# A change to a kernel

A Trainium2 kernel in raw Bass. Each change is traced through the code before it is run; then its result is given, and at the end why.

## The inputs

From the reference program:

~~~python
D_MODEL = 1024
BATCH = 1
SEQ = 512
DEPTH = 1
HEAD_DIM = 64
MOBA_HEADS = 8
MOBA_BLOCK = 256
MOBA_TOPK = 3
SWA_Q_HEADS = 8
SWA_KV_HEADS = 2
SWA_WINDOW = 128
N_REL_BUCKETS = 32
REL_MAX_DISTANCE = 2048
D_FF = 4 * D_MODEL
Q_CHUNK = 128
NORM_EPS = 1e-6
MOBA_WIDTH = MOBA_HEADS * HEAD_DIM
SWA_Q_WIDTH = SWA_Q_HEADS * HEAD_DIM
SWA_KV_WIDTH = SWA_KV_HEADS * HEAD_DIM
N_ATTN_HEADS = MOBA_HEADS + SWA_Q_HEADS
IN_WIDTH = 3 * MOBA_WIDTH + SWA_Q_WIDTH + 2 * SWA_KV_WIDTH + 2 * D_MODEL
kernel_name = "hybrid_moba_swa_gated_block"
_drawn_inputs = setup_inputs
def setup_inputs(seed: int = 0) -> dict:
    key = jax.random.key(seed)
    ks = jax.random.split(key, 20)
    f32 = jnp.float32
    nrm = lambda k, shape, s: jax.random.normal(k, shape, f32) * s
    return {
        "x": nrm(ks[0], (BATCH, SEQ, D_MODEL), 1.0),
        "rel_bias": nrm(ks[1], (N_REL_BUCKETS, N_ATTN_HEADS), 0.5),
        "g_mix": 1.0 + nrm(ks[2], (DEPTH, D_MODEL), 0.02),
        "w_in": nrm(ks[3], (DEPTH, D_MODEL, IN_WIDTH), D_MODEL ** -0.5),
        "b_gate": nrm(ks[4], (DEPTH, 2 * D_MODEL), 0.02),
        "q_norm_a": 1.0 + nrm(ks[5], (DEPTH, HEAD_DIM), 0.02),
        "k_norm_a": 1.0 + nrm(ks[6], (DEPTH, HEAD_DIM), 0.02),
        "q_norm_b": 1.0 + nrm(ks[7], (DEPTH, HEAD_DIM), 0.02),
        "k_norm_b": 1.0 + nrm(ks[8], (DEPTH, HEAD_DIM), 0.02),
        "sinks": nrm(ks[9], (DEPTH, SWA_Q_HEADS), 0.5),
        "w_branch_a": nrm(ks[10], (DEPTH, MOBA_WIDTH, D_MODEL), MOBA_WIDTH ** -0.5),
        "w_branch_b": nrm(ks[11], (DEPTH, SWA_Q_WIDTH, D_MODEL), SWA_Q_WIDTH ** -0.5),
        "w_out": nrm(ks[12], (DEPTH, D_MODEL, D_MODEL), D_MODEL ** -0.5),
        "g_ffn": 1.0 + nrm(ks[13], (DEPTH, D_MODEL), 0.02),
        "w_ff1": nrm(ks[14], (DEPTH, D_MODEL, D_FF), D_MODEL ** -0.5),
        "w_ff2": nrm(ks[15], (DEPTH, D_FF, D_MODEL), D_FF ** -0.5),
    }
def setup_inputs(seed=0):
    import zlib
    import numpy as np
    out = dict(_drawn_inputs(seed))
    spreads = {}
    factors = {'g_mix': 8.0,
     'b_gate': 8.0,
     'q_norm_a': 8.0,
     'k_norm_a': 8.0,
     'q_norm_b': 8.0,
     'k_norm_b': 8.0,
     'sinks': 29.841,
     'g_ffn': 8.669}
    for name, (base, spread) in spreads.items():
        noise = np.random.default_rng([zlib.crc32(name.encode()), seed]).standard_normal(out[name].shape)
        drawn = base * np.exp(spread * noise) if base else spread * noise
        out[name] = __import__('jax').numpy.asarray(drawn.astype(out[name].dtype))
    for name, factor in factors.items():
        out[name] = (out[name] * factor).astype(out[name].dtype)
    return out
~~~

## The kernel

This version passes the check below. Parts that the changes do not touch are left out, as marked.

~~~python
import numpy as np
import concourse.bass as bass
from concourse import mybir
from contextlib import ExitStack
D, S, HD, DFF = 1024, 512, 64, 4096
P = 128
KT = D // P
QT = S // P
NBUCKET, MAXDIST, WINDOW = 32, 2048, 128
EPS = 1e-6
MASK = -1e30
NH = 16
N_QKV, N_GATE, N_BRANCH, N_OUT = 18, 16, 8, 8
G_GATE = N_QKV
G_BRANCH = G_GATE + N_GATE
G_OUT = G_BRANCH + N_BRANCH
G_FF = G_OUT + N_OUT
CHUNKS, TILES = 8, 4
# ... lines 19 to 24 left out
FIRST = 2
WARM_UP = 10
QKV_KIND = ["k", "q", "q", "v", "q", "v", "q", "v"] + ["k", "q"] * 4 + ["v"] * 2
QKV_TILE = [0, 1, 2, 0, 3, 1, 4, 2] + [5, 9, 6, 10, 7, 11, 8, 12] + [3, 4]
FIRST_A = 8
Y_B, Y_A = 1, 9
C_MIX, C_FFN, C_BGATE, C_NORM, C_SINK, N_PAR = 0, 8, 16, 32, 36, 44
T_A, T_B, N_TAB = 0, 640, 1024
B11, B12, B21, B22 = range(4)
PRODUCTS = 7
X_BANK, Z_BANK, Y_BANK = 0, 2, 4
BANK_OF = [X_BANK, Z_BANK, Y_BANK, X_BANK, Z_BANK, Y_BANK, Z_BANK]
READ_LAST = [3, 6, 5, 0, 1, 2, 4]
OPENS = (0, 1, 2)
SUM_OF = [None, 1, 3, 0, 3, 1, 2]
# ... lines 40 to 45 stand in the diff
    return C_NORM + (0 if slab < FIRST_A else 2) + (QKV_KIND[slab] == "q")
def build(nc, x_t, slabs, params, table, onehot, tab_dram, out):
    F32, R = mybir.dt.float32, mybir.dt.float32r
    ALU, ACT = mybir.AluOpType, mybir.ActivationFunctionType
    ctx = ExitStack()
    with ctx:
        def sb(name, shape, dt):
            return ctx.enter_context(nc.sbuf_tensor(name, shape, dt))
        def two(name, shape):
            at = nc.sbuf_base
            first = sb(name, shape, R)
            return first, nc.alloc_sbuf_tensor_at(name + "_again", shape, F32, offset=at)
        def sem(name):
            return ctx.enter_context(nc.semaphore(name))
        w_raw = sb("w_raw", [P, RAW, D], F32)
        w_hi, w_lo = sb("w_hi", [P, WS, D], R), sb("w_lo", [P, WS, D], R)
        x_hi, x_hi_again = two("x_hi", [P, KT, S])
        x_lo, x_lo_again = two("x_lo", [P, KT, S])
        qk_hi, qk_hi_again = two("qk_hi", [P, 13, S])
# ... lines 65 to 79 left out
        bank = [ctx.enter_context(nc.psum_tensor(f"bank{i}", [P, 512], F32)) for i in range(8)]
# ... lines 81 to 97 left out
        raw_b = [flat(bias_m[:, 0:2, :]), flat(bias_m[:, 2:4, :]),
                 flat(qk_hi_again[:, 8:10, :]), flat(qk_hi_again[:, 10:12, :])]
        t_1, t_2 = flat(qk_lo_again[:, 8:10, :]), flat(qk_lo_again[:, 10:12, :])
# ... lines 101 to 112 left out
        sums = [[store[:, 8 + 2 * (m + 2 * (j // 2)) + j % 2, :] for m in range(2)] for j in range(4)]
# ... lines 114 to 122 left out
        out_stored = sem("out_stored")
# ... lines 124 to 154 left out
        relu_ready, u_ready, s_ready = sem("relu_ready"), sem("u_ready"), sem("s_ready")
        u_hi_ready, u_lo_ready = sem("u_hi_ready"), sem("u_lo_ready")
        b_arrived = [sem(f"b_arrived{i}") for i in range(4)]
# ... lines 158 to 164 stand in the diff
        def v_count(slab):
            return sum(kind == "v" for kind in QKV_KIND[:slab])
        def read(g):
            return g - N_QKV + 1
        def acc(g):
            return bank[(0, 1, 2, 6, 7)[g % 5]]
        def is_v(g):
            return QKV_KIND[g] == "v"
# ... lines 173 to 175 left out
        HEADS = [slice(0, HD), slice(HD, P)]
# ... lines 177 to 181 left out
        def reversed_tiles(i, qt):
            k0, nk = key_tiles(i, qt)
            return slice(P * k0, P * (k0 + nk))
        def scores_at(i, e, qt):
            at = S // 2 if (qt % 2 == 0 if i < 8 else qt == 0) else 0
            return bank[3 + e][:, at:at + P * key_tiles(i, qt)[1]]
# ... lines 188 to 197 left out
        def branch_banks(n):
            return (bank[3], bank[1]) if n % 2 else (bank[0], bank[4])
        def y_bank(e):
            return bank[2] if e else bank[7]
# ... lines 202 to 208 stand in the diff
            return c * (2 * PRODUCTS) + (2 * PRODUCTS + 2 * k + m + 1)
        def freed_count(k, c):
            return product_count(FREED_BY[k], 1, c) - (2 * PRODUCTS if FREED_BY[k] >= k else 0)
        def sum_at(k, m):
# ... lines 213 to 218 stand in the diff
        def load_first(engine, g):
            engine.dma_start(w_raw[:, g, 0:FIRST * P], slabs[g][:, 0:FIRST * P]).then_inc(first_arrived[g], 16)
        def load_rest(engine, g):
# ... lines 222 to 224 left out
        def _(sp):
            def load_slab(g):
                if g >= RAW:
                    if g < RAW + 2:
                        sp.wait_ge(first_ready, g - RAW + 1)
                        sp.wait_ge(rest_ready, g - RAW + 1)
                    else:
                        sp.wait_ge(w_lo_ready, g - RAW)
                sp.dma_start(w_raw[:, g % RAW, :], slabs[g]).then_inc(arrived[g % RAW], 16)
            def load_bias(i):
                if i >= 4:
                    sp.wait_ge(max_ready, 8 * (i // 2 - 1))
                else:
                    sp.wait_ge(tab_stored, 16)
                at, n = (T_B, 2 * P) if i < 8 else (T_A, S)
# ... lines 240 to 250 left out
            def slab_of(c, g):
                if isinstance(c, int):
                    return slabs[c * TILES + g]
                at = sp.snap(c * TILES + g)
                return slabs[bass.ds(at, 1)].rearrange("a p n -> (a p) n")
            for g in range(2, G_FF + AHEAD):
                if g == 16:
                    sp.wait_ge(tab_copied, 2)
                    sp.dma_start(tab_dram, tab).then_inc(tab_stored, 16)
# ... lines 260 to 265 left out
                if G_BRANCH + 6 <= g < G_OUT + 6:
                    n = g - G_BRANCH - 6
                    sp.wait_ge(acc_read, read(G_BRANCH + n))
                    sp.dma_start(store[:, n, :], x_t[n]).then_inc(x2_arrived[n], 16)
                if G_OUT + 5 <= g < G_OUT + 9:
                    if g == G_OUT + 5:
                        sp.wait_ge(max_ready, 2 * STEPS)
                        sp.wait_ge(slab_done, G_OUT)
                    b = (B11, B12, B22, B21)[g - G_OUT - 5]
                    load_down(b, slabs[G_DOWN + b])
                load_slab(g)
            def load_up(j, c):
# ... lines 278 to 301 stand in the diff
            pool.wait_ge(ident_ready, 1)
            pool.affine_select(out=ident[:, :], in_=ident[:, :], compare_op=ALU.not_equal, fill=1.0,
                               base=0, pattern=[[-1, P]], channel_multiplier=1).then_inc(ident_ready, 1)
            def split_lo(g, count, lots=1):
                pool.wait_ge(w_hi_ready, count)
                pool.tensor_tensor(w_lo[:, g % WS, :], w_raw[:, g % RAW, :],
                                   w_hi[:, g % WS, :].bitcast(F32), ALU.subtract).then_inc(w_lo_ready, lots)
            def qk_split_lo(g):
                t, n = QKV_TILE[g], qk_count(g)
                pool.wait_ge(qk_hi_ready, n + 1)
                pool.tensor_tensor(qk_lo[:, t, :], pre[n % 2], qk_hi[:, t, :].bitcast(F32),
                                   ALU.subtract).then_inc(qk_lo_ready, 1)
            def normalise(step):
                for u, i, e, qt in units(step):
                    n = P * key_tiles(i, qt)[1]
                    pool.wait_ge(rec_ready, step + 1)
                    pool.tensor_scalar(probs[:, u % 4, 0:n], probs[:, u % 4, 0:n], rec[:, u % 8:u % 8 + 1], 1.0,
                                       ALU.mult, ALU.mult).then_inc(probs_ready, 1)
# ... lines 320 to 338 left out
            for g in range(LATE + 2, G_FF + 3):
                split_lo(g, g + 3)
            def up_lo(j, c):
                split_lo(G_FF + j, c * TILES + (G_FF + j + 3))
            def down_lo(k, c):
                pool.wait_ge(unit_hi_ready, unit_count(k, c))
                pool.tensor_tensor(unit_lo[SLOT[k]], unit_from[k], unit_hi[SLOT[k]].bitcast(F32),
                                   ALU.subtract).then_inc(b_lo_ready, 1)
# ... lines 347 to 354 stand in the diff
                chunk_lows(c)
            chunk_lows(CHUNKS - 1, True)
        @block.scalar
        def _(act):
            def split_hi(g, c=0):
                act.wait_ge(arrived[g % RAW], 16 * (g // RAW + 1) + c * (16 * TILES // RAW))
                if g >= WS:
                    act.wait_ge(slab_done, c * TILES + (g - WS + 1))
                act.activation(w_hi[:, g % WS, :], w_raw[:, g % RAW, :], ACT.Copy).then_inc(w_hi_ready, 1)
            def hi_part(g, part, loaded):
                act.wait_ge(loaded, 16)
                act.activation(w_hi[:, g, part], w_raw[:, g, part], ACT.Copy).then_inc(w_hi_ready, 1)
# ... lines 367 to 370 left out
            for k in range(KT):
                if k == 1:
                    hi_part(0, slice(0, FIRST * P), first_arrived[0])
# ... lines 374 to 408 left out
            def qkv_root(g):
                n = qk_count(g)
                act.wait_ge(ss_read, n + 1)
                if n >= 2:
                    act.wait_ge(fix_ready, 2 * (n - 1))
                power(root[n % 2], root_sq[n % 2], mean_sq[n % 2], root_ready, 3 * n + 3)
            split_hi(3)
            qkv_square(0)
            qkv_square(1)
            for g in range(2, N_QKV):
                split_hi(g + 2)
                if not is_v(g):
                    qkv_square(g)
                if g == 2:
                    act.wait_ge(ms_ready, 1)
                    power(r_root, r_root_sq, r_inv_sq, r_root_ready, 3)
                    qkv_root(0)
                    qkv_root(1)
# ... lines 427 to 437 stand in the diff
                    n = P * key_tiles(i, qt)[1]
                    if i < 8:
# ... lines 440 to 449 left out
            def probs_t_hi(step):
                for u, i, e, qt in units(step):
                    keys = reversed_tiles(i, qt)
                    act.wait_ge(pt_done, u + 1)
                    act.activation(pt_hi[:, slot(u), keys], bank[5 + e][:, keys], ACT.Copy).then_inc(pt_hi_ready, 1)
# ... lines 455 to 469 left out
            for step in range(STEPS + 2):
# ... lines 471 to 475 left out
                if step >= 2 and step % 2 == 0:
                    split_hi(G_GATE + 2 + (step - 2) // 2)
# ... lines 478 to 487 left out
            for n in range(N_BRANCH):
                split_hi(G_BRANCH + n + 2)
# ... lines 490 to 492 left out
                act.activation(x_hi[:, n, :], tmp_a, ACT.Copy).then_inc(m_hi_ready, 1)
            def x1_rows_copy(n):
                act.wait_ge(x1t_done, n + 1)
# ... lines 496 to 505 stand in the diff
                act.wait_ge(slab_done, c * TILES + (G_FF + j + 1))
                act.activation(u_raw[:, j % TILES, :], bank[7 - j % 2][:, :], ACT.Relu).then_inc(relu_ready, 1)
            def square(j, c):
                act.wait_ge(relu_ready, c * TILES + (j + 1))
                u = u_raw[:, j % TILES, :]
                act.activation(u, u, ACT.Square).then_inc(u_ready, 1)
            def down_hi(k, c):
                if k in T_UNITS:
                    act.wait_ge(t_ready, c * 4 + {1: 2, 2: 1, 4: 3, 6: 4}[k])
                else:
                    act.wait_ge(b_arrived[{0: B11, 3: B21, 5: B22}[k]], c * 16 + 16)
                act.wait_ge(product_done, freed_count(k, c))
                act.activation(unit_hi[SLOT[k]], unit_from[k], ACT.Copy).then_inc(unit_hi_ready, 1)
            def u_part_hi(k, c):
                if k in (1, 2, 4, 5):
                    act.wait_ge(s_ready, c * 4 + {4: 1, 2: 2, 1: 3, 5: 4}[k])
                else:
                    act.wait_ge(u_ready, c * TILES + (3 if k == 0 else 4))
                act.activation(halves(x_hi[:, k, :]), u_from[k], ACT.Copy).then_inc(u_hi_ready, 1)
# ... lines 525 to 531 stand in the diff
                relu(1, c)
                split_hi(G_FF + 3, c)
                square(1, c)
                if first:
                    act.wait_ge(x1_rows_ready, KT)
                    mean_squares(0)
# ... lines 538 to 545 stand in the diff
                if first:
                    mean_squares(2)
                    mean_squares(3)
                relu(3, c)
# ... lines 550 to 565 stand in the diff
            x1_rows_copy(KT - 1)
# ... lines 567 to 573 stand in the diff
            for a in range(2):
                for b in range(2):
                    last = dve.memset(head_ones[HD * a:HD * (a + 1), HD * b:HD * (b + 1)].bitcast(F32),
                                      1.0 / HD if a == b else 0.0)
            last.then_inc(const_ready, 1)
            dve.memset(tabw[NBUCKET:NBUCKET + 1, :], MASK).then_inc(const_ready, 1)
            dve.wait_ge(par_arrived, 16)
            for a in (1, 3):
                col = par[:, C_NORM + a:C_NORM + a + 1]
                dve.tensor_scalar(col, col, HD ** -0.5, None, ALU.mult).then_inc(par_ready, 1)
            sinks = par[:, C_SINK:C_SINK + 8]
            dve.tensor_scalar(sinks, sinks, -1.0, None, ALU.mult).then_inc(par_ready, 1)
            def split_first(g):
                part = slice(0, FIRST * P)
                dve.wait_ge(w_hi_ready, 2 * g + 1)
                dve.tensor_tensor(w_lo[:, g, part], w_raw[:, g, part], w_hi[:, g, part].bitcast(F32),
                                  ALU.subtract).then_inc(first_ready, 1)
            def split_rest(g):
                part = slice(FIRST * P, D)
# ... lines 593 to 636 left out
            def qk_norm(g):
                n = qk_count(g)
                dve.wait_ge(root_ready, 3 * n + 3)
                if n:
                    dve.wait_ge(pre_ready, n)
                refine(fix, root[n % 2], root_sq[n % 2], mean_sq[n % 2], fix_ready, 2 * n + 2)
                dve.wait_ge(fix_ready, 2 * n + 2)
                if n >= 2:
                    dve.wait_ge(qk_lo_ready, n - 1)
                dve.wait_ge(par_ready, 2)
                c = norm_column(g)
                to = pre[n % 2][:, ::-1] if QKV_KIND[g] == "k" else pre[n % 2]
                dve.scalar_tensor_tensor(out=to, in0=acc(g)[:, :], scalar=par[:, c:c + 1],
                                         in1=fix, op0=ALU.mult, op1=ALU.mult).then_inc(pre_ready, 1)
# ... lines 651 to 657 left out
            def v_split_lo(g):
                t = QKV_TILE[g]
                dve.wait_ge(v_hi_ready, v_count(g) + 1)
                dve.tensor_tensor(v_parts[:, t, :, 1::2, :],
                                  bank[5][:, :].rearrange("p (t e d) -> p t e d", t=QT, e=2),
                                  v_parts[:, t, :, 0::2, :].bitcast(F32),
                                  ALU.subtract).then_inc(v_lo_ready, 1)
            def table_half(h):
                dve.wait_ge(tab_done, h + 1)
                dve.tensor_copy(tab[:, S * h:S * h + S], bank[5][0:NH, :]).then_inc(tab_copied, 1)
# ... lines 668 to 672 left out
            for g in range(2, N_QKV):
                if g in (10, 11):
                    table_half(g - 10)
                if not is_v(g):
                    qk_split_squares(g)
                else:
                    v_scale(g)
                if g == 2:
                    dve.wait_ge(r_root_ready, 3)
# ... lines 682 to 690 stand in the diff
            def scores_max(u, i, e, qt):
                n = P * key_tiles(i, qt)[1]
                step = u // 2
# ... lines 694 to 698 left out
                dve.tensor_tensor_reduce(
                    out=probs[:, u % 4, 0:n], in0=scores_at(i, e, qt), in1=bias_m[:, i % 4, 0:n],
                    scale=-1.0, scalar=par[:, C_SINK + i:C_SINK + i + 1] if i < 8 else 3e38,
                    op0=ALU.add, op1=ALU.min, accum_out=neg[:, u % 8:u % 8 + 1]).then_inc(max_ready, 1)
# ... lines 703 to 743 left out
            for n in range(N_BRANCH):
# ... lines 745 to 751 left out
                dve.tensor_tensor(tmp_b, branch_banks(n)[0][:, :], store[:, 8 + n, :],
                                  ALU.mult).then_inc(acc_read, 1)
                if g + 2 == LATE:
                    dve.wait_ge(w_hi_ready, LATE + 3)
                    dve.wait_ge(w_lo_ready, LATE - 1)
                    dve.tensor_tensor(w_lo[:, LATE % WS, :], w_raw[:, LATE % RAW, :],
                                      w_hi[:, LATE % WS, :].bitcast(F32), ALU.subtract).then_inc(w_lo_ready, 1)
                dve.wait_ge(part_ready, n + 1)
                dve.wait_ge(acc_read, read(g))
                dve.tensor_tensor(tmp_a, tmp_a, tmp_b, ALU.add).then_inc(m_ready, 1)
                dve.wait_ge(m_hi_ready, n + 1)
                dve.tensor_tensor(x_lo[:, n, :], tmp_a, x_hi[:, n, :].bitcast(F32),
                                  ALU.subtract).then_inc(m_lo_ready, 1)
            for n in range(N_OUT):
                g = G_OUT + n
                dve.wait_ge(slab_done, g + 1)
                dve.wait_ge(x2_arrived[n], 16)
                dve.tensor_tensor(store[:, n, :], bank[5 + n % 2][:, :], store[:, n, :],
                                  ALU.add).then_inc(acc_read, 1)
                dve.wait_ge(x1_hi_ready, n + 1)
                dve.scalar_tensor_tensor(out=qk_lo[:, n, :], in0=store[:, n, :],
# ... lines 773 to 790 stand in the diff
                                  ALU.subtract).then_inc(t_lo_ready, 1)
            def u_part_lo(k, c):
                dve.wait_ge(u_hi_ready, u_count(k, c))
                dve.tensor_tensor(halves(x_lo[:, k, :]), u_from[k], halves(x_hi[:, k, :]).bitcast(F32),
                                  ALU.subtract).then_inc(u_lo_ready, 1)
            def u_sums_even(c):
                dve.wait_ge(u_ready, c * TILES + 3)
# ... lines 798 to 810 stand in the diff
                to = sums[j][m]
                dve.scalar_tensor_tensor(out=to, in0=product, scalar=factor(j, m), in1=to,
                                         op0=ALU.mult, op1=ALU.add).then_inc(ready, 1)
            def add_product(k, m, c):
                dve.wait_ge(product_done, product_count(k, m, c))
                if k == 4:
                    dve.wait_ge(sum_read, product_count(2, m, c))
                out_ = bank[BANK_OF[k] + m][:, :]
                if k == 0:
# ... lines 820 to 827 stand in the diff
                            down_lo(4, c)
                        if (k, m) == (3, 0):
                            down_lo(6, c)
            dve.memset(flat(pt_lo_again[:, 2:4, :]), 0.0).then_inc(sum_read, 2 * PRODUCTS)
            weight_sums(0)
            u_sums_even(0)
            u_sums(0)
            dve.wait_ge(ms2_ready, QT)
            dve.tensor_scalar(r2, ms2, 1.0 / D, EPS, ALU.mult, ALU.add).then_inc(r2_ready, 1)
            dve.wait_ge(r2_ready, 1)
# ... lines 838 to 856 stand in the diff
            for m in range(2):
                dve.wait_ge(product_done, product_count(0, m, c))
                out_ = bank[X_BANK + m][:, :]
                scaled(1, m, out_, rest_sum_ready)
                scaled(3, m, out_, rest_sum_ready)
                scaled(2, m, out_, sum_read)
            def last_products(k, m, ready):
                dve.wait_ge(product_done, product_count(k, m, c))
                scaled(SUM_OF[k], m, bank[BANK_OF[k] + m][:, :], ready)
            dve.wait_ge(rest_sum_ready, 10)
            last_products(1, 0, sum_read)
            down_lo(4, c)
            last_products(1, 1, sum_read)
            last_products(2, 0, sum_read)
            last_products(2, 1, sum_read)
            last_products(3, 0, out_ready)
# ... lines 873 to 881 stand in the diff
                last = None
                for a, (wh, wl, xh, xl) in enumerate(pairs):
                    first, end = start and a == 0, stop and a == len(pairs) - 1
                    pe.matmul(out_, wh, xh, start=first, stop=False)
                    pe.matmul(out_, wh, xl, start=False, stop=False)
                    last = pe.matmul(out_, wl, xh, start=False, stop=end)
                return last
            def weight(g, kt):
                c = slice(P * kt, P * kt + P)
                return w_hi[:, g % WS, c], w_lo[:, g % WS, c]
            def slab_part(g, acc, moving, kts, start=True, stop=True):
                return products(acc[:, :], [weight(g, kt) + moving(kt) for kt in kts], start, stop)
            def from_x(kt):
                return x_hi[:, kt, :], x_lo[:, kt, :]
# ... lines 896 to 905 left out
            def v_transpose(g):
# ... lines 907 to 911 left out
                for t in range(QT):
                    last = pe.transpose(bank[5][:, P * t:P * t + P], pre_v[:, P * t:P * t + P], ident[:, :])
# ... lines 914 to 944 left out
            for kt in range(KT):
                high, low = weight(0, kt)
# ... lines 947 to 957 left out
            for g in range(N_QKV):
# ... lines 959 to 964 left out
                for kt in range(KT):
# ... lines 966 to 970 left out
                    last = slab_part(g, acc(g), from_x, [kt], kt == 0, kt == KT - 1)
# ... lines 972 to 981 left out
            def scores(step):
                steps = score_steps(step)
                if step and steps:
                    pe.wait_ge(max_ready, 2 * step)
                for of in steps:
                    for a in range(3):
                        for u, i, e, qt in units(of):
                            k0, nk = key_tiles(i, qt)
                            q = (qk_lo if a == 1 else qk_hi)[HEADS[e], q_tile(i), P * qt:P * qt + P]
                            k = (qk_lo if a == 2 else qk_hi)[HEADS[e], k_tile(i), P * k0:P * (k0 + nk)]
                            last = pe.matmul(scores_at(i, e, qt), q, k, start=(a == 0), stop=(a == 2))
                            if a == 2:
                                last.then_inc(scores_done, 1)
            def probs_transpose(step):
                for u, i, e, qt in units(step):
# ... lines 997 to 1000 left out
                    for j in range(nk):
                        r = P * (k0 + j)
                        last = pe.transpose(bank[5 + e][:, r:r + P], probs[:, u % 4, P * j:P * j + P], ident[:, :])
                    last.then_inc(pt_done, 1)
            def values(step):
                for (u, i, e, high), (_, _, _, low) in zip(units(step - 1), units(step)):
# ... lines 1007 to 1014 left out
                    for r, qt, count in work:
                        at = e if qt == low else e + 2
# ... lines 1017 to 1021 left out
                        last = pe.matmul(y_bank(e)[0:HD, qs], v_parts[:, v, r, 2 * e, :], pt_lo[:, slots, keys],
                                         start=False, stop=((r, qt, count) == work[-1]), skip_group_check=True)
                    if low == 0:
                        last.then_inc(pv_done, 1)
            def gate_part(j, kts, stop):
# ... lines 1027 to 1033 left out
                last = slab_part(g, bank[j % 2], from_x, kts, kts[0] == 0, stop)
                if stop:
                    last.then_inc(slab_done, 1)
            pe.wait_ge(qk_lo_ready, qk_count(FIRST_A))
            pe.wait_ge(ss_read, N_QK)
            for step in range(STEPS):
                if step == 2:
                    pe.wait_ge(pre_ready, N_QK)
                    pe.wait_ge(pre_v_ready, N_V)
# ... lines 1043 to 1051 stand in the diff
                    after(N_QKV - 1)
                if step >= 3 and step % 2:
                    values(step - 2)
# ... lines 1055 to 1065 left out
            def branch_a(n, kts):
                last = slab_part(G_BRANCH + n, branch_banks(n)[1], lambda kt: from_qk(Y_A + kt - 4), kts,
                                 kts[0] == 4, kts[-1] == 7)
                if kts[-1] == 7:
                    last.then_inc(slab_done, 1)
# ... lines 1071 to 1086 left out
            def out_part(n, kts):
# ... lines 1088 to 1092 left out
                for kt in kts:
                    if n == 0:
                        pe.wait_ge(m_lo_ready, kt + 1)
                    last = slab_part(g, bank[5 + n % 2], from_x, [kt], kt == 0, kt == KT - 1)
                if kts[-1] == KT - 1:
                    last.then_inc(slab_done, 1)
            def x1_transpose(n):
                pe.wait_ge(acc_read, read(G_OUT + n))
                if n >= 5:
                    pe.wait_ge(x1_rows_ready, n - 4)
                for t in range(QT):
                    last = pe.transpose(bank[n % 5][:, P * t:P * t + P], store[:, n, P * t:P * t + P], ident[:, :])
                    if (n, t) == (N_OUT - 2, 0):
                        last.then_inc(product_done, 2 * PRODUCTS)
                last.then_inc(x1t_done, 1)
# ... lines 1108 to 1115 left out
            def up(j, c):
                g = G_FF + j
                pe.wait_ge(w_lo_ready, c * TILES + g)
# ... lines 1119 to 1124 stand in the diff
                else:
                    pe.wait_ge(b_lo_ready, c * 3 + (B_UNITS.index(k) + 1))
                pe.wait_ge(u_lo_ready, u_count(k, c))
                if k == 0:
                    pe.wait_ge(x1_rows_ready, KT)
                high, low = (halves(of[SLOT[k]]) for of in (unit_hi, unit_lo))
                for m in range(2):
                    back = READ_LAST[k]
                    if final and k == 6:
# ... lines 1134 to 1164 stand in the diff
    nf = np.maximum(n, 1).astype(np.float32)
    large = exact + (np.log(nf / np.float32(exact)) / np.float32(np.log(MAXDIST / exact))
                     * np.float32(NBUCKET - exact)).astype(np.int32)
    return np.where(n < exact, n, np.minimum(large, NBUCKET - 1))
def distance_onehot():
    hot = np.zeros((NBUCKET + 1, N_TAB), np.float32)
    for at, n, limit in ((T_A, T_B, S), (T_B, N_TAB - T_B, WINDOW)):
        d = np.arange(n) - (P - 1)
        row = np.where((d >= 0) & (d < limit), rel_bucket(d), NBUCKET)
        hot[row, at + np.arange(n)] = 1.0
# ... lines 1175 to 1178 left out
def kernel(**inputs):
# ... lines 1180 to 1185 left out
    at = np.cumsum([0, wa, wa, wa, wa, 2 * HD, 2 * HD, D])
# ... lines 1187 to 1221 left out
~~~

## The check

Each version is built for the chip and then run in the instruction-level simulator with its race detector on. The run must end, and the outputs must be finite and agree with the reference within bounds. A version can fail by a data race, a semaphore race, a deadlock, NaN or inf, wrong values, a read of memory that it has not written, or a refusal by the build. The simulator fills memory that was never written with NaN and refuses most reads of bytes that still belong to an earlier tile. The race detector takes semaphore waits and drains, with what follows from them, as order. Queue order serves between TensorE's matmuls and transposes, except in the row-tile case below; on another engine it does not order a compute instruction's write after an earlier compute instruction's read, whatever the distance. It also counts as data races, when nothing orders them, two engines on one PSUM bank and 32-partition quadrant, reads included; two matmuls from different row tiles of one tiling mode into one bank and quadrant; and two Pool instructions in which different Q7 cores both read or both write the same 16 partitions, the cores being counted from each operand's start partition. A wait on an engine's compute instruction covers its earlier compute instructions. Most reads of SBUF or PSUM bytes last written under another tensor's name are refused, padding included.

## Change 1, to the kernel above

~~~diff
--- before.py
+++ after.py
@@ -40,6 +40,8 @@
 SLOT = [0, 1, 2, 3, 0, 1, 2]
 FREED_BY = [4, 5, 6, 3, 0, 1, 2]
 U_ORDER = [0, 4, 1, 2, 3, 5, 6]
+LAST_UNITS = [0, 3, 1, 2, 4, 5, 6]
+LAST_HALF = 7
 T_UNITS, B_UNITS = (1, 2, 4, 6), (0, 3, 5)
 STEPS = 4 * NH // 2
 def norm_column(slab):
@@ -158,7 +160,7 @@
         t_ready, t_lo_ready, b_lo_ready = sem("t_ready"), sem("t_lo_ready"), sem("b_lo_ready")
         unit_hi_ready = sem("unit_hi_ready")
         product_done, sum_read = sem("product_done"), sem("sum_read")
-        rest_sum_ready = sem("rest_sum_ready")
+        rest_sum_ready, half_done = sem("rest_sum_ready"), sem("half_done")
         out_ready = sem("out_ready")
         def qk_count(slab):
             return sum(kind != "v" for kind in QKV_KIND[:slab])
@@ -202,7 +204,8 @@
         def y_part(i):
             return store[0:HD, 14 + i % 2, :] if i < NH - 4 else bias_m[0:HD, i % 2, :]
         def unit_count(k, c):
-            return c * PRODUCTS + (k + 1)
+            order = LAST_UNITS if isinstance(c, int) and c == CHUNKS - 1 else range(PRODUCTS)
+            return c * PRODUCTS + (list(order).index(k) + 1)
         def u_count(k, c):
             return c * PRODUCTS + (U_ORDER.index(k) + 1)
         def product_count(k, m, c):
@@ -213,6 +216,7 @@
             return common[m] if k == 0 else sums[SUM_OF[k]][m]
         def tokens(j, m):
             return m + 2 * (j // 2)
+        HALVES = [slice(0, S // 2), slice(S // 2, S)]
         def factor(j, m):
             t = tokens(j, m)
             return r2[:, t:t + 1]
@@ -278,24 +282,29 @@
                 src = slab_of(c, G_FF + j)
                 sp.wait_ge(w_lo_ready, c * TILES + (G_FF + j - RAW))
                 sp.dma_start(w_raw[:, (G_FF + j) % RAW, :], src).then_inc(arrived[(G_FF + j) % RAW], 16)
-            def reload(b, k, c):
+            def reload(b, done, count, c):
                 src = slab_of(c, G_DOWN + TILES + b)
-                sp.wait_ge(product_done, product_count(k, 1, c))
+                sp.wait_ge(done, count)
                 load_down(b, src)
             def loads(c, ups):
                 for j in ups:
                     load_up(j, c)
-                reload(B11, 2, c)
-                reload(B12, 4, c)
-                reload(B22, 5, c)
-                reload(B21, 5, c)
+                reload(B11, product_done, product_count(2, 1, c), c)
+                reload(B12, product_done, product_count(4, 1, c), c)
+                reload(B22, b_lo_ready, c * 3 + 3, c)
+                reload(B21, t_lo_ready, c * 4 + 4, c)
             with sp.Fori(0, CHUNKS - 2) as c:
                 loads(c, range(AHEAD, AHEAD + TILES))
             loads(CHUNKS - 2, [AHEAD])
-            for n, (j, m) in enumerate((j, m) for j in (0, 3, 1, 2) for m in range(2)):
-                sp.wait_ge(out_ready, n + 1)
-                sp.dma_start(out[tokens(j, m)][:, S * (j % 2):S * (j % 2 + 1)], sums[j][m]).then_inc(out_stored, 16)
-            sp.wait_ge(out_stored, 16 * 8)
+            def store_part(count, j, m, part):
+                sp.wait_ge(out_ready, count)
+                at = slice(S * (j % 2) + part.start, S * (j % 2) + part.stop)
+                sp.dma_start(out[tokens(j, m)][:, at], sums[j][m][:, part]).then_inc(out_stored, 16)
+            for n, (j, m) in enumerate([(j, m) for j in (0, 3, 1, 2) for m in range(2)][:-1]):
+                store_part(n + 1, j, m, slice(0, S))
+            for h, part in enumerate(HALVES):
+                store_part(8 + h, 2, 1, part)
+            sp.wait_ge(out_stored, 16 * 9)
         @block.gpsimd
         def _(pool):
             pool.memset(ident[:, :], 0.0).then_inc(ident_ready, 1)
@@ -347,8 +356,10 @@
             def chunk_lows(c, last=False):
                 down_lo(0, c)
                 up_lo(3, c)
+                if not last:
+                    up_lo(4, c)
                 down_lo(3, c)
-                for j in () if last else (4, 5, 6):
+                for j in () if last else (5, 6):
                     up_lo(j, c)
                 down_lo(5, c)
             with pool.Fori(0, CHUNKS - 1) as c:
@@ -427,11 +438,13 @@
                 if g == 3:
                     qkv_hi(0)
                     qkv_hi(1)
+                if g == 4:
+                    qkv_root(2)
                 if g >= 4 and not is_v(g - 2):
                     qkv_hi(g - 2)
                 if is_v(g - 1):
                     v_hi(g - 1)
-                if g >= 3 and not is_v(g - 1):
+                if g > 3 and not is_v(g - 1):
                     qkv_root(g - 1)
             def exps(step):
                 for u, i, e, qt in units(step):
@@ -496,10 +509,10 @@
                 act.activation(x1_rows[:, :, P * n:P * n + P], bank[n % 5][:, :].rearrange("p (t n) -> p t n", t=QT),
                                ACT.Copy).then_inc(x1_rows_ready, 1)
             for n in range(N_OUT):
+                split_hi(G_OUT + n + 2)
                 act.wait_ge(acc_read, read(G_OUT + n))
                 act.activation(qk_hi[:, n, :], store[:, n, :], ACT.Copy,
                                scale=par[:, C_FFN + n:C_FFN + n + 1]).then_inc(x1_hi_ready, 1)
-                split_hi(G_OUT + n + 2)
                 if n:
                     x1_rows_copy(n - 1)
             def relu(j, c):
@@ -525,7 +538,7 @@
             def mean_squares(t):
                 act.activation(flat(store[:, 2 * t:2 * t + 2, :]), x1_rows[:, t, :], ACT.Square,
                                accum_out=ms2[:, t:t + 1]).then_inc(ms2_ready, 1)
-            def chunk(c, first=False, last=False):
+            def chunk(c, first=False):
                 down_hi(0, c)
                 down_hi(1, c)
                 down_hi(2, c)
@@ -538,8 +551,7 @@
                     mean_squares(1)
                 down_hi(3, c)
                 relu(2, c)
-                if not last:
-                    split_hi(G_FF + 4, c)
+                split_hi(G_FF + 4, c)
                 square(2, c)
                 u_part_hi(0, c)
                 u_part_hi(4, c)
@@ -550,16 +562,34 @@
                 square(3, c)
                 for k in U_ORDER[2:]:
                     u_part_hi(k, c)
-                if not last:
-                    split_hi(G_FF + 5, c)
-                    split_hi(G_FF + 6, c)
+                split_hi(G_FF + 5, c)
+                split_hi(G_FF + 6, c)
                 down_hi(4, c)
-                if not last:
-                    act.wait_ge(u_lo_ready, c * PRODUCTS + PRODUCTS)
-                    relu(4, c)
-                    square(4, c)
+                act.wait_ge(u_lo_ready, c * PRODUCTS + PRODUCTS)
+                relu(4, c)
+                square(4, c)
                 down_hi(5, c)
                 down_hi(6, c)
+            def last_chunk(c):
+                down_hi(0, c)
+                relu(1, c)
+                split_hi(G_FF + 3, c)
+                square(1, c)
+                down_hi(3, c)
+                relu(2, c)
+                square(2, c)
+                u_part_hi(0, c)
+                u_part_hi(4, c)
+                relu(3, c)
+                square(3, c)
+                down_hi(1, c)
+                u_part_hi(1, c)
+                u_part_hi(2, c)
+                down_hi(2, c)
+                for k in (3, 5, 6):
+                    u_part_hi(k, c)
+                for k in (4, 5, 6):
+                    down_hi(k, c)
             relu(0, 0)
             split_hi(G_FF + 2)
             square(0, 0)
@@ -567,7 +597,7 @@
             chunk(0, first=True)
             with act.Fori(1, CHUNKS - 1) as c:
                 chunk(c)
-            chunk(CHUNKS - 1, last=True)
+            last_chunk(CHUNKS - 1)
         @block.vector
         def _(dve):
             dve.memset(ones[:, :], 1.0 / D).then_inc(const_ready, 1)
@@ -682,9 +712,11 @@
                     refine(r_all[:, :], r_root, r_root_sq, r_inv_sq, r_ready, 2)
                     qk_norm(0)
                     qk_norm(1)
+                if g == 4:
+                    qk_norm(2)
                 if is_v(g - 1):
                     v_split_lo(g - 1)
-                if g >= 3 and not is_v(g - 1):
+                if g > 3 and not is_v(g - 1):
                     qk_norm(g - 1)
                 if not is_v(g):
                     qk_mean(g)
@@ -773,18 +805,26 @@
                                          scalar=par[:, C_FFN + n:C_FFN + n + 1],
                                          in1=qk_hi[:, n, :].bitcast(F32), op0=ALU.mult,
                                          op1=ALU.subtract).then_inc(x1_lo_ready, 1)
-            def weight_sums(c):
+            def weight_sum_1(c):
                 dve.wait_ge(b_arrived[B11], c * 16 + 16)
                 dve.wait_ge(b_arrived[B12], c * 16 + 16)
                 dve.tensor_tensor(t_1, raw_b[B12], raw_b[B11], ALU.subtract).then_inc(t_ready, 1)
+            def weight_sum_2(c):
                 dve.wait_ge(b_arrived[B22], c * 16 + 16)
                 dve.wait_ge(t_ready, c * 4 + 1)
                 dve.tensor_tensor(t_2, raw_b[B22], t_1, ALU.subtract).then_inc(t_ready, 1)
+            def weight_sum_3(c):
+                dve.tensor_tensor(raw_b[B12], raw_b[B22], raw_b[B12], ALU.subtract).then_inc(t_ready, 1)
+            def weight_sum_4(c):
+                dve.wait_ge(b_arrived[B21], c * 16 + 16)
+                dve.tensor_tensor(t_2, raw_b[B21], t_2, ALU.subtract).then_inc(t_ready, 1)
+            def weight_sums(c):
+                weight_sum_1(c)
+                weight_sum_2(c)
                 down_lo(1, c)
                 down_lo(2, c)
-                dve.tensor_tensor(raw_b[B12], raw_b[B22], raw_b[B12], ALU.subtract).then_inc(t_ready, 1)
-                dve.wait_ge(b_arrived[B21], c * 16 + 16)
-                dve.tensor_tensor(t_2, raw_b[B21], t_2, ALU.subtract).then_inc(t_ready, 1)
+                weight_sum_3(c)
+                weight_sum_4(c)
             def down_lo(k, c):
                 dve.wait_ge(unit_hi_ready, unit_count(k, c))
                 dve.tensor_tensor(unit_lo[SLOT[k]], unit_from[k], unit_hi[SLOT[k]].bitcast(F32),
@@ -798,13 +838,15 @@
                 dve.tensor_tensor(s_3, a11, a21, ALU.subtract).then_inc(s_ready, 1)
                 u_part_lo(0, c)
                 u_part_lo(4, c)
-            def u_sums(c):
+            def u_sums_odd(c):
                 dve.wait_ge(u_ready, c * TILES + 4)
                 dve.tensor_tensor(a21, a21, a22, ALU.add).then_inc(s_ready, 1)
                 dve.wait_ge(s_ready, c * 4 + 2)
                 dve.tensor_tensor(s_2, a21, a11, ALU.subtract).then_inc(s_ready, 1)
                 dve.wait_ge(s_ready, c * 4 + 3)
                 dve.tensor_tensor(s_4, a12, s_2, ALU.subtract).then_inc(s_ready, 1)
+            def u_sums(c):
+                u_sums_odd(c)
                 for k in U_ORDER[2:]:
                     u_part_lo(k, c)
             def scaled(j, m, product, ready):
@@ -820,8 +862,8 @@
                     dve.tensor_tensor(common[m], out_, common[m], ALU.add).then_inc(sum_read, 1)
                 else:
                     scaled(SUM_OF[k], m, out_, sum_read)
-            def add_products(c):
-                for k in range(PRODUCTS):
+            def add_products(c, products=PRODUCTS):
+                for k in range(products):
                     for m in range(2):
                         add_product(k, m, c)
                         if (k, m) == (1, 0):
@@ -838,19 +880,38 @@
             dve.reciprocal(r2, r2).then_inc(r2_ready, 1)
             dve.wait_ge(r2_ready, 2)
             add_products(0)
-            with dve.Fori(1, CHUNKS - 1) as c:
+            with dve.Fori(1, CHUNKS - 2) as c:
                 weight_sums(c)
                 u_sums_even(c)
                 u_sums(c)
                 add_products(c)
-            c = CHUNKS - 1
-            weight_sums(c)
+            b, c = CHUNKS - 2, CHUNKS - 1
+            weight_sums(b)
+            u_sums_even(b)
+            u_sums(b)
+            add_products(b, 5)
+            weight_sum_1(c)
+            weight_sum_2(c)
+            weight_sum_3(c)
             u_sums_even(c)
-            dve.wait_ge(sum_read, product_count(0, -1, c))
+            dve.wait_ge(sum_read, product_count(4, 1, b))
             for j in (1, 3):
                 for m in range(2):
                     scaled(j, m, common[m], rest_sum_ready)
-            u_sums(c)
+            dve.wait_ge(rest_sum_ready, 4)
+            u_sums_odd(c)
+            add_product(5, 0, b)
+            add_product(5, 1, b)
+            down_lo(1, c)
+            u_part_lo(1, c)
+            add_product(6, 0, b)
+            u_part_lo(2, c)
+            add_product(6, 1, b)
+            weight_sum_4(c)
+            down_lo(2, c)
+            for k in (3, 5, 6):
+                u_part_lo(k, c)
+            dve.wait_ge(sum_read, product_count(6, 1, b))
             for m in range(2):
                 scaled(2, m, common[m], rest_sum_ready)
             dve.wait_ge(rest_sum_ready, 6)
@@ -873,9 +934,24 @@
             down_lo(6, c)
             last_products(3, 1, out_ready)
             dve.wait_ge(sum_read, product_count(2, 1, c))
-            for k in (4, 5, 6):
-                for m in range(2):
-                    last_products(k, m, out_ready)
+            last_products(4, 0, out_ready)
+            to, part = sums[2][1], HALVES[1]
+            dve.wait_ge(product_done, product_count(4, 1, c))
+            dve.scalar_tensor_tensor(out=to[:, part], in0=bank[Z_BANK + 1][:, part], scalar=factor(2, 1),
+                                     in1=to[:, part], op0=ALU.mult, op1=ALU.add).then_inc(rest_sum_ready, 1)
+            last_products(4, 1, out_ready)
+            last_products(5, 0, out_ready)
+            last_products(5, 1, out_ready)
+            last_products(6, 0, out_ready)
+            dve.wait_ge(rest_sum_ready, 11)
+            for h, part in enumerate(HALVES):
+                product = bank[LAST_HALF if h else Z_BANK + 1]
+                if h:
+                    dve.wait_ge(product_done, product_count(6, 1, c))
+                else:
+                    dve.wait_ge(half_done, 1)
+                dve.scalar_tensor_tensor(out=to[:, part], in0=product[:, part], scalar=factor(2, 1), in1=to[:, part],
+                                         op0=ALU.mult, op1=ALU.add).then_inc(out_ready, 1)
         @block.tensor
         def _(pe):
             def products(out_, pairs, start, stop):
@@ -1043,9 +1119,9 @@
                     pe.wait_ge(v_lo_ready, N_V)
                 if step == STEPS // 2:
                     pe.wait_ge(qk_lo_ready, N_QK)
+                scores(step)
                 if step >= 2:
                     probs_transpose(step - 2)
-                scores(step)
                 kts = [0, 1, 2, 3] if step % 2 == 0 else [4, 5, 6, 7]
                 gate_part(step // 2, kts, step % 2 == 1)
                 if step == 0:
@@ -1119,6 +1195,16 @@
                 if j >= 2:
                     pe.wait_ge(relu_ready, c * TILES + (j - 1))
                 slab_part(g, bank[7 - j % 2], from_qk, range(KT)).then_inc(slab_done, 1)
+            def product_part(k, m, out_, high, low, cols, opens):
+                to = out_[:, cols]
+                for p in range(2):
+                    at = slice(S // 2 * p + P * m, S // 2 * p + P * m + P)
+                    u_high, u_low = x_hi[:, k, at], x_lo[:, k, at]
+                    pe.matmul(to, u_high, high[:, p, cols], start=(opens and p == 0), stop=False,
+                              skip_group_check=True)
+                    pe.matmul(to, u_high, low[:, p, cols], start=False, stop=False, skip_group_check=True)
+                    last = pe.matmul(to, u_low, high[:, p, cols], start=False, stop=(p == 1), skip_group_check=True)
+                return last
             def product(k, c, final=False):
                 if k in T_UNITS:
                     pe.wait_ge(t_lo_ready, c * 4 + (T_UNITS.index(k) + 1))
@@ -1134,31 +1220,34 @@
                         pe.wait_ge(out_ready, 3 + m)
                     else:
                         pe.wait_ge(sum_read, product_count(back, m, c) - (2 * PRODUCTS if back >= k else 0))
-                    out_ = bank[BANK_OF[k] + m][:, :]
-                    for p in range(2):
-                        at = slice(S // 2 * p + P * m, S // 2 * p + P * m + P)
-                        u_high, u_low = x_hi[:, k, at], x_lo[:, k, at]
-                        pe.matmul(out_, u_high, high[:, p, :], start=(k in OPENS and p == 0), stop=False,
-                                  skip_group_check=True)
-                        pe.matmul(out_, u_high, low[:, p, :], start=False, stop=False, skip_group_check=True)
-                        last = pe.matmul(out_, u_low, high[:, p, :], start=False, stop=(p == 1),
-                                         skip_group_check=True)
-                    last.then_inc(product_done, 1)
+                    out_ = bank[BANK_OF[k] + m]
+                    if final and (k, m) == (6, 1):
+                        product_part(k, m, out_, high, low, HALVES[0], False).then_inc(half_done, 1)
+                        product_part(k, m, bank[LAST_HALF], high, low, HALVES[1], True).then_inc(product_done, 1)
+                    else:
+                        product_part(k, m, out_, high, low, slice(0, S), k in OPENS).then_inc(product_done, 1)
             pe.wait_ge(w_lo_ready, G_FF)
             for kt in range(KT):
                 pe.wait_ge(x1_lo_ready, kt + 1)
                 last = slab_part(G_FF, bank[7], from_qk, [kt], kt == 0, kt == KT - 1)
             last.then_inc(slab_done, 1)
             x1_transpose(N_OUT - 1)
-            with pe.Fori(0, CHUNKS - 1) as c:
+            with pe.Fori(0, CHUNKS - 2) as c:
                 for j in range(1, TILES + 1):
                     up(j, c)
                 for k in range(PRODUCTS):
                     product(k, c)
+            b, c = CHUNKS - 2, CHUNKS - 1
+            for j in range(1, TILES + 1):
+                up(j, b)
+            for k in range(5):
+                product(k, b)
             for j in range(1, TILES):
-                up(j, CHUNKS - 1)
+                up(j, c)
+            for k in (5, 6):
+                product(k, b)
             for k in range(PRODUCTS):
-                product(k, CHUNKS - 1, True)
+                product(k, c, True)
 def rel_bucket(n):
     n = np.maximum(n, 0)
     exact = NBUCKET // 2
~~~

### Trace

1. Hunks in order.
- `LAST_UNITS`, `LAST_HALF = 7`, semaphore `half_done`: constants for the last chunk. `unit_count` uses the new order when c is the int 7. `HALVES` is columns 0:256 and 256:512.
- SP: reload of B22 waits on `b_lo_ready`, B21 on `t_lo_ready`; the last output tile is stored in two halves, nine stores in all.
- Pool: `up_lo(4)` moves before `down_lo(3)`.
- ACT: `qkv_root(2)` moves to g=4; `split_hi` goes first in the out loop; `last_chunk` is new.
- DVE: `qk_norm(2)` moves to g=4; weight sums are cut in four; chunks 6 and 7 interleave; the final product is added by halves.
- PE: `scores` moves before `probs_transpose`; chunk 6 products 5 and 6 follow the ups of chunk 7; (6,1) of chunk 7 is split over banks 3 and 7.

2. Loop ranges. PE runs 0..5 in the loop, then b=6 and c=7. DVE runs 0, then 1..5, then b and c. ACT runs 0, 1..6, then `last_chunk(7)`. Pool runs 0..6 and 7. SP runs 0..5 and 6. Every chunk occurs once everywhere.

3. Do the unit counts match? `last_chunk` issues `down_hi` 0,3 then 1, 2, then 4,5,6, exactly `LAST_UNITS`. Pool waits for unit 3 at 49+2=51. DVE waits for unit 1 at 52 and unit 2 at 53. The `u_part_hi` order is 0,4,1,2,3,5,6, equal to `U_ORDER`. Low parts of T units come as 1,2,4,6, matching `T_UNITS.index(k)`.

4. Reloads. B22 is read by `down_hi(5)`, Pool `down_lo(5)`, `weight_sum_2` and `weight_sum_3`. `b_lo_ready` c*3+3 covers the first two. SP has already waited for product (4,1), which needed `t_lo_ready` c*4+3, issued by DVE after `weight_sum_3`. B21 is read by unit 3's high and low, covered by the preceding b_lo wait, and by `weight_sum_4`, which precedes `down_lo(6)`, the fourth t_lo increment. Both reloads are ordered, and the arrival counts of chunk c have been consumed by then.

5. Weight sums of chunk 7. Can `weight_sum_1` overwrite t_1 early? Product 2 of chunk 6 consumed the high and low of t_1, and `add_product(2,...)` waited on it. Can `weight_sum_2` overwrite t_2 while `down_lo(6,b)` reads it? Product 6 of b has not run, so the old chain is gone. But `dve.wait_ge(t_ready, c * 4 + 1)` waits for `weight_sum_1`, a later DVE instruction, which covers `down_lo(6,b)`. ACT's read of t_2 was covered inside `down_lo(6,b)`. `weight_sum_3` writes B12 after that same wait has covered its reader.

6. `weight_sum_4(7)` writes t_2, apparently unit 1's source, after `down_lo(1,7)`. ACT's read and the t_2 write are closed by unit_hi count 52. DVE's own read in `down_lo(1,7)` has no printed self-wait before the write. `unit_from` is left out, so the alias cannot be settled. The relation is not created by this diff: earlier the same read stood closer to the same write with no wait between. It stays a residual doubt.

7. Progress across chunks 6 and 7. PE finishes product (4,6), then up(1,7) to up(3,7). up(2,7) needs relu(4,6), which ACT issues after u_lo count 49; DVE gives that before `add_products(6,5)`. up(3,7) needs relu(1,7), behind `down_hi(0,7)`, whose freed product is (4,1,6), already issued, and whose B11 reload waits only for product 2. Its low weight needs `up_lo(3,7)` on Pool, behind `down_lo(0,7)`; both are served. `down_hi(3,7)` needs B21, whose reload needs `down_lo(6,6)`, and DVE reaches that within the first five products.

8. DVE next takes `u_sums_even(7)`, needing square(2,7), then `u_sums_odd`, needing square(3,7) and so up(3,7). PE goes on to product(5,6) with all its inputs ready. ACT's `down_hi(1,7)` waits for (5,1,6), and DVE's `down_lo(1,7)` follows. PE product 6 waits for sum_read of product 4, already given. ACT's `down_hi(2,7)` needs (6,1,6), which PE reaches without DVE's later work. No cycle appears.

9. Are operands of the pending products 5 and 6 overwritten? x_hi parts 0 and 4 belong to finished products. Part 5 is written after `down_hi(1,7)` waited for (5,1,6); part 6 after `down_hi(2,7)` waited for (6,1,6). Slots 1 and 2 use the same frees. relu into `u_raw` follows the u_lo 49 wait.

10. Sums. sum_read after (4,1,6) is 14+84+10=108, equal to `product_count(4,1,6)`. The common part goes into sums 1 and 3, then `rest_sum_ready` 4 is awaited before `add_product(5,...)` touches sum 1. `product_count(6,1,6)` is 112. rest_sum_ready reaches 6, then 10. Sum 2 receives product 6 of b before its common part.

11. The split. Z holds products 1+4+6. The right half of (6,1) goes alone to bank 7, so 1+4 must be added separately; DVE does that from bank 3 after (4,1), raising `rest_sum_ready` to 11. sums[2][1] was last written by the product-0 step, covered by sum_read 118. PE's overwrite of bank 3 waits for out_ready 4, raised after both DVE reads. The left half accumulates with its bits still set; the right has start=True at p=0. Bank 7 was last read by relu(2,7), completed before any chunk 7 product. In PSUM terms the Trainium skill's PSUM page asks for guards per bank and quadrant: DVE reads bank 3 after `half_done` while PE writes bank 7, a different bank. out_ready runs 1..7, then 8 and 9; SP waits 8 and 9 and ends at 144.

12. Operands: `to[:, part]` is 256 fp32 columns, one PSUM input and one SBUF tensor, legal. The matmul slices `high[:, p, cols]` and the output have equal widths.

13. QKV: at g=4 ACT does square(4), root(2), then hi(2); DVE does the squares of 4, norm(2), then mean(4). This is the n-before-n-1 alternation used at g=10 and later. mean_sq[0], needed by n=2, is not rewritten by n=3. PE's QKV waits are left out; bank 2 is reused at g=7, later.

14. PE `scores(step)` waits for max of step-1. The reuse of probs by that max concerns step-3, transposed at PE step-1, earlier. DVE's loop body is left out; only pt work of step-2 ahead of max(step-1) would cycle. The transposes use banks 5 and 6, not 3 and 4.

15. ACT `split_hi(G_OUT+n+2)` waits at most for slabs whose banks need older acc_reads, and DVE's older x1_hi waits are served. Pool's `up_lo(4)` needs split_hi after relu(2), which depends on up(2), not on `down_lo(3)`. ACT has issued `down_hi(3)` before it.

16. Weighing: no printed fault is certain. The riskiest new access is `weight_sum_2(7)` writing t_2 before product 6 of chunk 6, closed by the wait on `t_ready` c*4+1. Remaining risks are the hidden attention loop (deadlock) and the t_2 read in step 6 (race). The forecast is a pass.

Verdict before the run: it passes the check (chance of passing: 84 in 100).

### Result

The version passed the check. It also gave the right result on a Trainium2 chip.

## Why change 1 passed

A near version failed with a data race:

~~~text
PsumBankConflict: PSUM bank conflict (core 0): DVE READ(bank3) and the earlier PE WRITE(bank3) both use PSUM bank 3, partitions 0-31, and nothing orders them: the earlier instruction is PE instruction #3241 and engine DVE is only synchronized with PE instructions through #3235.
Prior Instruction I-5967 :  PE Matmult out=[dt.float32@bank3_set+256:[[512, 128], [1, 256]]] in=[dt.float32r@v_parts_set+2816:[[5120, 128], [1, 256]], dt.float32r@x_lo_set+3456:[[4096, 128], [1, 128]]] start_tensor_calc=False stop_tensor_calc=True tile_size=(128, 128) tile_position=(0, 0)  update:S[product_done]++1
[cut]
~~~

From that version to this one (the hunks that bear on the fault; 4 others are left out):

~~~diff
--- before.py
+++ after.py
@@ -42,4 +42,5 @@
 U_ORDER = [0, 4, 1, 2, 3, 5, 6]
 LAST_UNITS = [0, 3, 1, 2, 4, 5, 6]
+LAST_HALF = 7
 T_UNITS, B_UNITS = (1, 2, 4, 6), (0, 3, 5)
 STEPS = 4 * NH // 2
@@ -928,10 +935,16 @@
             last_products(3, 1, out_ready)
             dve.wait_ge(sum_read, product_count(2, 1, c))
-            for k in (4, 5):
-                for m in range(2):
-                    last_products(k, m, out_ready)
+            last_products(4, 0, out_ready)
+            to, part = sums[2][1], HALVES[1]
+            dve.wait_ge(product_done, product_count(4, 1, c))
+            dve.scalar_tensor_tensor(out=to[:, part], in0=bank[Z_BANK + 1][:, part], scalar=factor(2, 1),
+                                     in1=to[:, part], op0=ALU.mult, op1=ALU.add).then_inc(rest_sum_ready, 1)
+            last_products(4, 1, out_ready)
+            last_products(5, 0, out_ready)
+            last_products(5, 1, out_ready)
             last_products(6, 0, out_ready)
-            to, product = sums[2][1], bank[Z_BANK + 1]
+            dve.wait_ge(rest_sum_ready, 11)
             for h, part in enumerate(HALVES):
+                product = bank[LAST_HALF if h else Z_BANK + 1]
                 if h:
                     dve.wait_ge(product_done, product_count(6, 1, c))
@@ -1183,10 +1196,10 @@
                     pe.wait_ge(relu_ready, c * TILES + (j - 1))
                 slab_part(g, bank[7 - j % 2], from_qk, range(KT)).then_inc(slab_done, 1)
-            def product_part(k, m, out_, high, low, cols):
+            def product_part(k, m, out_, high, low, cols, opens):
                 to = out_[:, cols]
                 for p in range(2):
                     at = slice(S // 2 * p + P * m, S // 2 * p + P * m + P)
                     u_high, u_low = x_hi[:, k, at], x_lo[:, k, at]
-                    pe.matmul(to, u_high, high[:, p, cols], start=(k in OPENS and p == 0), stop=False,
+                    pe.matmul(to, u_high, high[:, p, cols], start=(opens and p == 0), stop=False,
                               skip_group_check=True)
                     pe.matmul(to, u_high, low[:, p, cols], start=False, stop=False, skip_group_check=True)
@@ -1210,8 +1223,8 @@
                     out_ = bank[BANK_OF[k] + m]
                     if final and (k, m) == (6, 1):
-                        product_part(k, m, out_, high, low, HALVES[0]).then_inc(half_done, 1)
-                        product_part(k, m, out_, high, low, HALVES[1]).then_inc(product_done, 1)
+                        product_part(k, m, out_, high, low, HALVES[0], False).then_inc(half_done, 1)
+                        product_part(k, m, bank[LAST_HALF], high, low, HALVES[1], True).then_inc(product_done, 1)
                     else:
-                        product_part(k, m, out_, high, low, slice(0, S)).then_inc(product_done, 1)
+                        product_part(k, m, out_, high, low, slice(0, S), k in OPENS).then_inc(product_done, 1)
             pe.wait_ge(w_lo_ready, G_FF)
             for kt in range(KT):
~~~

The easiest place to break is product (6,1) of the last chunk, where DVE starts on the left half while PE is still writing the right half. This version sends the right half to another bank: `product_part(k, m, bank[LAST_HALF], high, low, HALVES[1], True)`. PE writes bank 7 while DVE reads bank 3 after `half_done`. Because bank 7 then holds product 6 alone, DVE first adds the right columns of bank 3, holding products 1 and 4, and raises `rest_sum_ready` to 11. PE writes bank 3 again only after `out_ready` 4, which follows both DVE reads. Bank 7 was last read by relu(2,7), and its first matmul has start=True.

The near version put both halves in bank 3. Its message shows a PE write at `bank3_set+256` that increments `product_done`, and a DVE read of bank 3 synchronized only through #3235. #3241 is six matmuls later, exactly one half, so the DVE read is the one behind `half_done`. The rule is in the message and the PSUM skill page: two engines must be ordered per bank and quadrant, and disjoint columns do not help. That page measured such collisions on trn2; the near version on a chip is not run.

The trace in hindsight. The forecast was right. Step 11 decided it: it names the bank 7 target, the separate addition of the right half and the bank rule. Its counts recompute: `out_ready` 1 to 9, `rest_sum_ready` 11, `sum_read` 118 and 9 × 16 = 144.

Step 2 is false: "Every chunk occurs once everywhere". SP calls `loads` only for chunks 0 to 6; `loads(6)` fetches chunk 7's data, so chunk 7 has no SP pass of its own. Step 6 is also wrong that the old code had "no wait between" the read and the write: the `unit_hi_ready` wait in `down_lo(2, c)` and the `b_arrived[B21]` wait stood there, though neither is shown to cover DVE's own read.

Step 6 rested on the left-out `unit_from`, step 13 on left-out QKV waits and step 14 on the left-out attention loop. The pass settles the possible deadlock and the checker's view of the `t_2` overwrite. It does not show that any line orders that overwrite.

To carry over. When a change lets another engine read part of a PSUM result before the rest is written, check that the remaining writes go to another bank or quadrant or wait for that read, and that any partial sum left in the old bank is still added exactly once.
